# A change to a kernel

A Trainium2 kernel in raw Bass for eight cores. Each change is traced through the code before it is run; then its result is given, and at the end why.

## The inputs

From the reference program:

~~~python
D_MODEL = 1024
BATCH = 8
SEQ = 2048
DEPTH = 1
D_CONF = D_MODEL // 2
D_SC = D_MODEL // 2
GROUP = 128
CONF_KERNEL = 31
SC_KERNEL = 3
N_BRANCH = 2
D_FF = int(math.ceil(8 * D_MODEL / 3 / 256) * 256)
D_IN = 2 * D_CONF + 3 * D_SC + N_BRANCH * D_MODEL
RMS_EPS = 1e-6
LN_EPS = 1e-5
kernel_name = "hybrid_conformer_shortconv_gated_adaln_block"
def setup_inputs(seed: int = 0) -> dict:
    key = jax.random.key(seed)
    ks = jax.random.split(key, 24)
    L, D = DEPTH, D_MODEL
    n = lambda k, shape, s: (jax.random.normal(k, shape, jnp.float32) * s)
    return {
        "x": n(ks[0], (BATCH, SEQ, D), 1.0),
        "c": n(ks[1], (BATCH, D), 1.0),
        "w_ada": n(ks[2], (L, D, 6 * D), 0.3 * D ** -0.5),
        "b_ada": n(ks[3], (L, 6 * D), 0.02),
        "norm1_g": 1.0 + n(ks[4], (L, D), 0.02),
        "w_in": n(ks[5], (L, D, D_IN), D ** -0.5),
        "b_glu": n(ks[6], (L, 2 * D_CONF), 0.02),
        "conf_dw_w": n(ks[7], (L, CONF_KERNEL, D_CONF), CONF_KERNEL ** -0.5),
        "conf_dw_b": n(ks[8], (L, D_CONF), 0.02),
        "conf_ln_g": 1.0 + n(ks[9], (L, D_CONF), 0.02),
        "conf_ln_b": n(ks[10], (L, D_CONF), 0.02),
        "conf_w_out": n(ks[11], (L, D_CONF, D), D_CONF ** -0.5),
        "conf_b_out": n(ks[12], (L, D), 0.02),
        "sc_dw_w": n(ks[13], (L, SC_KERNEL, D_SC), SC_KERNEL ** -0.5),
        "sc_w_out": n(ks[14], (L, D_SC, D), D_SC ** -0.5),
        "b_gate": n(ks[15], (L, N_BRANCH * D), 0.02),
        "w_o": n(ks[16], (L, D, D), D ** -0.5),
        "norm2_g": 1.0 + n(ks[17], (L, D), 0.02),
        "w_gu": n(ks[18], (L, D, 2 * D_FF), D ** -0.5),
        "w_down": n(ks[19], (L, D_FF, D), D_FF ** -0.5),
        "final_g": 1.0 + n(ks[20], (D,), 0.02),
    }
~~~

## The kernel

This version passes the check below. Parts that the changes do not touch are left out, as marked.

~~~python
from contextlib import ExitStack
import numpy as np
import concourse.bass as bass
import concourse.mybir as mybir
from concourse.bass_utils import run_bass_kernel_spmd
F32 = mybir.dt.float32
BF16 = mybir.dt.bfloat16
ALU = mybir.AluOpType
AF = mybir.ActivationFunctionType
NCORES = 8
S = 2048
TU = 512
NR = 4
KD = 8
KF = 22
NV = 260
# ... lines 17 to 21 left out
C_BADA, C_G1, C_BGLU, C_DWB, C_LNG, C_LNB, C_CBO, C_BGATE, C_G2, C_GF, C_DWW, C_SCW, C_EPSR, C_EPSL = (
    0, 48, 56, 64, 68, 72, 76, 84, 100, 108, 116, 244, 256, 257)
NARENA = 53200
O_XS, O_H, O_VEC, O_CST, O_MOD, O_GM, O_BP, M = 0, 65536, 98304, 99344, 100176, 100368, 100432, 100480
SLOT = {"A": M, "B": M + 8192, "C": M + 65536, "D": M + 73728, "CWO": M + 97536, "SWO": M + 49280, "E": M + 41088}
UW, XW, CW = 32 + S, 520, 2 + S
O_U, O_X, O_ST, O_C32, O_CBF, O_CSQ, O_MEAN, O_SQV2, O_RSTD2 = 0, 16640, 33280, 41472, 49664, 53760, 57856, 59904, 61952
O_S, O_V, O_T1, O_SIG = M + 64768, M + 81152, M + 57472, M + 97536
O_WADA, O_RS1, O_JUNK = M + 64768, M + 101632, (M + 105728, M + 49280)
O_XST = (M + 16384, M + 32768, O_X, O_S)
O_CVP, O_GCS, O_ACC = M + 16384, M + 32896, M + 36992
# ... lines 33 to 44 stand in the diff
        self.known, self.noted, self.count = {}, {}, {}
    def again(self):
# ... lines 47 to 51 left out
    def at(self, *key):
        return self.known[key] if self.known else ("mm", 0)
# ... lines 54 to 56 left out
    def wait_ge(self, sem, n):
        if self.had.get(sem, 0) < n:
            self.had[sem] = n
            self.e.wait_ge(self.sems[sem], n)
def _order():
    s = []
    pend = []
    bg = {"dma": 0, "dot": 0}
# ... lines 65 to 85 left out
    def bg_dma():
        if bg["dma"] < NBG:
            s.append(("bg_dma", bg["dma"]))
            bg["dma"] += 1
    def bg_start():
        s.append(("bg_c",))
        for _ in range(NRING):
            bg_dma()
    def bg_step():
        if bg["dot"] < NBG:
            s.append(("bg_dot", bg["dot"]))
            bg["dot"] += 1
# ... lines 98 to 104 stand in the diff
            s.append(("glu", j, r))
    u(2, 0)
# ... lines 107 to 112 left out
    s.extend([("xsh", 0), ("stap",)])
# ... lines 114 to 137 left out
    s.extend([("load", "w4", 0, "CWO"), ("load", "w8", 5, "A")])
    conv(3)
    bg_start()
    for r in range(NR):
# ... lines 142 to 146 left out
    for m in range(KD):
        for r in range(NR):
            s.append(("gate", m, r))
            bg_step()
# ... lines 151 to 157 stand in the diff
        n = place["n"]
        if n < len(loads) - 4:
            s.append(("load",) + loads[n] + ("CDAB"[n % 4],))
# ... lines 161 to 192 stand in the diff
        elif r == 1:
# ... lines 194 to 201 stand in the diff
    def nothing():
        pass
# ... lines 204 to 225 left out
    def group(h, q):
        s.append(("dga", h, q))
        if q < 3:
            s.extend(sums(h, q + 1))
        s.append(("dgb", h, q))
        s.extend([("sqf", 2 * h + 1, 2 * q + 1), ("sqf", 2 * h + 1, 2 * q), ("sqf", 2 * h, 2 * q), ("sqf", 2 * h, 2 * q + 1)])
    def ffn(h, rest):
        todo = []
        for j in range(22):
            if j in (12, 18, 20):
                todo.extend(pairs(h, {12: 0, 18: 1, 20: 2}[j]))
            if j == 19:
                todo.extend(sums(h, 0))
            if j in (10, 12) and h == 1:
                s.append(("back", (j - 10) // 2))
            for r in (2 * h, 2 * h + 1):
                gu(j, r)
                if j == 0 and h == 1:
# ... lines 244 to 249 stand in the diff
                    if todo:
                        s.append(todo.pop(0))
# ... lines 252 to 259 stand in the diff
        next_load()
    ffn(1, [("out", 0, k) for k in range(KD)] + [("out", 1, k) for k in range(KD)])
    for q in range(4):
        group(1, q)
    rest = [("out", f, k) for f in (3, 2) for k in range(KD)]
    for m in range(KD):
        s.extend([("dt", m), ("sqf", 4, m)])
        if m < 2:
            s.append(("stf", 3 - m))
        elif m == 2:
            s.extend([("sm", 0), ("sm", 1)])
# ... lines 271 to 298 left out
SC_W8 = (2, 3, 4)
SEMS = (
# ... lines 301 to 312 stand in the diff
    din = lambda n, s: nc.dram_tensor(n, s, F32, kind="ExternalInput").ap()
    xc_d = din("xc", [NR, 128, KD * TU])
    cb_d = din("cb", [128, 1024])
    wada_d = din("wada", [128, 48 * 1024])
    vecs_d = din("vecs", [128, NV])
# ... lines 318 to 323 left out
    with ExitStack() as st:
        arena = st.enter_context(nc.sbuf_tensor("arena", [128, NARENA], F32))
        ps = st.enter_context(nc.psum_tensor("ps", [128, 8 * TU], F32))
        sems = {n: st.enter_context(nc.semaphore("s_" + n)) for n in SEMS}
        def f32ap(off, n):
            assert off % 4 == 0 and off + 4 * n <= NARENA * 4, (off, n)
            return arena[:, off // 4: off // 4 + n]
# ... lines 331 to 333 left out
        def ring32(off, n, size=TU):
            return [f32ap(off + i * size * 4, size) for i in range(n)]
        xs = f32ap(O_XS, KD * S)
        hbuf = bfap(O_H, KD * S)
        vecs = f32ap(O_VEC, NV)
        cst = bfap(O_CST, 416)
        mod, gm, bp1 = f32ap(O_MOD, 48), f32ap(O_GM, 16), f32ap(O_BP, 8)
        ident32, ones_d, ones_c = cst[:, 0:32], cst[:, 128:256], cst[:, 256:384]
        slot = {k: bfap(v, 4096) for k, v in SLOT.items()}
        slot.update({"H%d" % i: bfap(O_HW + i * 5632, 2816) for i in range(4)})
        upad, xsh, stap = bfap(O_U, 4 * UW), bfap(O_X, 16 * XW), bfap(O_ST, 128 * 32)
        sbuf_s, vbuf, mixed = bfap(O_S, 4 * S), bfap(O_V, 4 * S), bfap(O_MIX, KD * S)
        c32, cbf, csq = f32ap(O_C32, 4 * TU), bfap(O_CBF, 4 * TU), bfap(O_CSQ, 4 * TU)
        mean_sb, sqv2, rstd2 = f32ap(O_MEAN, TU), f32ap(O_SQV2, TU), f32ap(O_RSTD2, TU)
        t1, sig, rs1 = ring32(O_T1, 2), ring32(O_SIG, 2), ring32(O_RS1, 2)
        wada, cact = ring32(O_WADA, NWR, 2048), f32ap(O_CBF, 1024)
# ... lines 350 to 352 left out
        cvp, gcs, acc = [f32ap(O_CVP + i * 8256, CW) for i in range(2)], ring32(O_GCS, 2), ring32(O_ACC, 2)
        gsb, gy = ring32(O_GSB, 2), ring32(O_GY, 2)
# ... lines 355 to 361 stand in the diff
        tsum = [[bfap(o, NP * NH[h]).rearrange("p (j t) -> p j t", t=NH[h]) for o in O_T[h]] for h in range(2)]
        wsum = [[[bfap(o, NP * 128) for o in b] for b in O_S4[h]] for h in range(2)]
        sq4 = [bfap(O_H + i * 512, 256) for i in range(KD)]
        otileb = ring32(O_OT, NOTB, NH[1])
        m1t, u2t, yt = [f32ap(O_M1[h], NH[h]) for h in range(2)], f32ap(O_U2, TU), f32ap(O_Y, TU)
        xhalf = xs[:, KD * 2 * TU:].rearrange("p (k t) -> p k t", t=2 * TU)
        sg, otile = ring32(O_SG, 2), ring32(O_OT, NOT)
        bank = [ps[:, b * TU:(b + 1) * TU] for b in range(8)]
        def vcol(c):
            return vecs[:, c:c + 1]
# ... lines 372 to 390 left out
        at = book.at
        def sig_of(sem, *keys):
            book.note(sem, 1, keys)
            return sems[sem], 1
        def landed(sem, *keys):
            book.note(sem, 16, keys)
            return sems[sem], 16
# ... lines 398 to 400 left out
        def _(e):
# ... lines 402 to 416 left out
            def group(out, pairs, *keys):
                n = len(pairs)
                for i, (lt, rh) in enumerate(pairs):
                    mm = e.matmul(out, lhsT=lt, rhs=rh, start=(i == 0), stop=(i == n - 1))
                mm.then_inc(*done(*keys))
# ... lines 422 to 450 left out
            def u_unit(j, r):
# ... lines 452 to 455 left out
                group(next_bank(("ub", j, r)), w8(s, blk, r), ("ub", j, r))
                group(next_bank(("ua", j, r)), w8(s, blk + 1, r), ("ua", j, r))
            def conv(j, r):
# ... lines 459 to 465 left out
                                      rhs=xsh[:, g * XW + 8 - m: g * XW + 8 - m + TU], start=(m == 0), stop=(m == 7))
# ... lines 467 to 479 stand in the diff
                wait_h(r)
                group(next_bank((kind, j, r)), w8(SC_SLOT[n // 4], n % 4, r), (kind, j, r))
            def gate(m, r):
# ... lines 483 to 486 left out
                group(next_bank(("ga", m, r)), w8(s, blk, r), ("ga", m, r))
# ... lines 488 to 498 left out
                group(out, [(slot["SWO"][:, kt * 1024 + m * 128: kt * 1024 + (m + 1) * 128], tile(vbuf, kt, r))
                            for kt in range(4)], ("gsc", m, r))
            def wo(m, r):
                out = next_bank(("wo", m, r))
                w.wait_ge(*at("w8", 9 + m // 4))
                for kt in range(KD):
                    w.wait_ge(*at("mix", kt, r))
                group(out, [(slot["AB"[m // 4]][:, kt * 512 + (m % 4) * 128: kt * 512 + (m % 4 + 1) * 128], tile(mixed, kt, r))
# ... lines 507 to 515 stand in the diff
                w.wait_ge(*at(*key))
                wait_h(r, "h2")
                group(next_bank(("gg", j, r)), w8(s, blk, r), ("gg", j, r))
                group(next_bank(("gv", j, r)), w8(s, blk + 1, r), ("gv", j, r))
# ... lines 520 to 533 left out
            def pair_a(h, q):
                s1, s2, s3, s4 = wsum[h][q % 2]
# ... lines 536 to 542 stand in the diff
                w.wait_ge(*at("ff", 20, 2 * h))
                w.wait_ge(*at("ff", 20, 2 * h + 1))
# ... lines 545 to 552 left out
            def pair_b(h, q):
                s4 = wsum[h][q % 2][3]
                w.wait_ge(*at("u2", h, q))
# ... lines 556 to 616 left out
        def _(e):
# ... lines 618 to 712 left out
            def bg_silu():
                w.wait_ge(*at("bg_c"))
                e.activation(out=cactG, in_=cactG, func=AF.Silu).then_inc(*sig_of("bg_silu", ("cactG",)))
            def gate(m, r):
                n = m * NR + r
                w.wait_ge(*at("mm_ga", m, r))
                if n > 0:
                    w.wait_ge(*at("gy", (n - 1) // NR, (n - 1) % NR))
# ... lines 721 to 725 left out
                if n > 0:
                    w.wait_ge(*at("mix", (n - 1) // NR, (n - 1) % NR))
                e.activation(out=gsb[1], in_=psum("gb", m, r), func=AF.Sigmoid, bias=vcol(C_BGATE + 8 + m)).then_inc(
                    *sig_of("gate_sig", ("sgb", m, r), ("freed", "gb", m, r)))
            def squares(name, x_key, mm_old, r):
                for k in range(KD):
# ... lines 732 to 734 left out
                    e.activation(out=sq2[k], in_=xk(k, r), func=AF.Square).then_inc(*sig_of("square_a", (name, r, k)))
# ... lines 736 to 743 left out
            def h2(r, k):
                if k % 2 == 0:
                    w.wait_ge(*at("tmp", r, k))
                    w.wait_ge(*at("gm2"))
                    w.wait_ge(*at("mm_gb", 7, r))
                    e.activation(out=hk(k, r), in_=tmpn[0], func=AF.Identity, bias=mod[:, 24 + k:25 + k], scale=gm[:, 8 + k:9 + k]).then_inc(
                        *sig_of("h_act", ("h2", r, k)))
            def gu(j, r):
# ... lines 752 to 758 left out
                    w.wait_ge(*at("xdn", 7, 0))
                e.activation(out=sg[i], in_=psum("gg", j, r), func=AF.Silu).then_inc(
# ... lines 761 to 767 stand in the diff
                w.wait_ge(*at("xdn", k, f))
                if f == 4:
                    dst = sq4[k]
                elif k != CHAIN[f][0]:
# ... lines 772 to 778 left out
                    dst = sqx[i]
                else:
                    dst = total[f % 2]
# ... lines 782 to 784 left out
                e.activation(out=dst[:, 0:n], in_=xf(k, f), func=AF.Square).then_inc(*sig_of("square_a", ("sqf", f, k)))
# ... lines 786 to 800 left out
            def store_last(q):
                for k in (2 * q, 2 * q + 1):
# ... lines 803 to 811 stand in the diff
                    opening()
                elif kind in ("glu", "u"):
# ... lines 814 to 834 left out
                elif kind == "bg_c":
                    bg_silu()
                elif kind == "gate":
                    gate(*a)
                elif kind == "sq2":
                    squares("sq2", ("xwo",), ("mm_st2", a[0] - 1) if a[0] else None, a[0])
                elif kind == "st2":
                    rstd_n("st2", a[0], ("xn", a[0] - 2, 7) if a[0] > 1 else None)
                elif kind == "h2":
# ... lines 844 to 851 stand in the diff
                    pair_copy(*a)
                elif kind == "stf":
# ... lines 854 to 858 left out
        def _(e):
# ... lines 860 to 862 left out
            def sq1_tile(k, r):
# ... lines 864 to 866 left out
                e.tensor_tensor(out=sq1[k], in0=xstk(k, r), in1=xstk(k, r), op=ALU.mult).then_inc(*sig_of("square_d", ("sq1", r, k)))
            def dot_pair(k):
# ... lines 869 to 873 left out
                e.scalar_tensor_tensor(out=junk[1], in0=wada[i][:, 1024:2048], scalar=1.0, in1=cact, op0=ALU.mult, op1=ALU.mult,
                                       accum_out=mod[:, 8 + k:9 + k]).then_inc(*sig_of("dot", ("dot_sc", k)))
                w.wait_ge(*at("wada", k, 0))
                e.scalar_tensor_tensor(out=junk[0], in0=wada[i][:, 0:1024], scalar=1.0, in1=cact, op0=ALU.mult, op1=ALU.mult,
                                       accum_out=mod[:, k:k + 1]).then_inc(*sig_of("dot", ("dot_sh", k)))
            def xhat(k, r):
# ... lines 880 to 882 left out
                e.tensor_tensor(out=xstk(k, r), in0=xstk(k, r), in1=rs1[r % 2], op=ALU.mult).then_inc(*sig_of("xhat", ("xhat", r, k)))
            def h1_tile(k, r):
# ... lines 885 to 887 left out
                e.tensor_scalar(out=hk(k, r), in0=xstk(k, r), scalar1=gm[:, k:k + 1], scalar2=mod[:, k:k + 1],
                                op0=ALU.mult, op1=ALU.add).then_inc(*sig_of("h_dve", ("h1", r, k)))
            def opening():
                e.memset(mod, 0.0).then_inc(*sig_of("setup", ("mod0",)))
                w.wait_ge(*at("vecs"))
                e.tensor_scalar(out=bp1, in0=vecs[:, C_BADA + 8:C_BADA + 16], scalar1=1.0, scalar2=None, op0=ALU.add).then_inc(
# ... lines 894 to 906 left out
            def glu(j, r):
# ... lines 908 to 911 left out
                e.scalar_tensor_tensor(out=upad[:, j * UW + 32 + r * TU: j * UW + 32 + (r + 1) * TU], in0=psum("ua", j, r),
                                       scalar=vcol(C_BGLU + j), in1=sig[i], op0=ALU.add, op1=ALU.mult).then_inc(
                    *sig_of("u_out", ("u", j, r), ("freed", "ua", j, r)))
            def build_stap():
                o3 = stap.rearrange("p (q c) -> p q c", c=32)
                wj = vecs[:, C_DWW:C_DWW + 128]
                i3 = bass.AP(ident32.tensor, ident32.offset, [list(ident32.ap[0]), [0, 128], [1, 32]])
                w3 = bass.AP(wj.tensor, wj.offset, [list(wj.ap[0]), [1, 128], [0, 32]])
# ... lines 920 to 931 stand in the diff
                    w.wait_ge(*at("rstd2", r - 1))
                e.scalar_tensor_tensor(out=sqv2, in0=mean_sb, scalar=-1.0, in1=mean_sb, op0=ALU.mult, op1=ALU.mult).then_inc(
# ... lines 934 to 936 left out
                e.tensor_tensor(out=sqv2, in0=psum("m2", r), in1=sqv2, op=ALU.add).then_inc(
                    *sig_of("ln_dve", ("var", r), ("freed", "m2", r)))
            def ln_s(j, r):
# ... lines 940 to 944 left out
                e.tensor_tensor(out=t1[i], in0=c32[:, j * TU:(j + 1) * TU], in1=mean_sb, op=ALU.subtract).then_inc(
# ... lines 946 to 948 left out
                e.tensor_tensor(out=t1[i], in0=t1[i], in1=rstd2, op=ALU.mult).then_inc(*sig_of("ln_dve", ("t1b", j, r)))
            def sc_v(j, r):
# ... lines 951 to 961 left out
                e.tensor_tensor(out=cv[:, 2 + r * TU: 2 + (r + 1) * TU], in0=psum("sc_v", j, r), in1=gcs[i], op=ALU.mult).then_inc(
                    *sig_of("sc_dve", ("cv_in", j, r), ("freed", "sc_v", j, r)))
            def sc_b(j, r):
# ... lines 965 to 967 left out
                e.scalar_tensor_tensor(out=acc[i], in0=cv[:, r * TU + 1: r * TU + 1 + TU], scalar=vcol(C_SCW + j * 3 + 1), in1=acc[i],
                                       op0=ALU.mult, op1=ALU.add).then_inc(*sig_of("sc_dve", ("acc1", j, r)))
                w.wait_ge(*at("acc1", j, r))
                e.scalar_tensor_tensor(out=acc[i], in0=cv[:, r * TU: r * TU + TU], scalar=vcol(C_SCW + j * 3), in1=acc[i],
                                       op0=ALU.mult, op1=ALU.add).then_inc(*sig_of("sc_dve", ("acc2", j, r)))
                w.wait_ge(*at("acc2", j, r))
                w.wait_ge(*at("mm_sc_b", j, r))
                e.tensor_tensor(out=tile(vbuf, j, r), in0=psum("sc_b", j, r), in1=acc[i], op=ALU.mult).then_inc(
                    *sig_of("sc_dve", ("v", j, r), ("freed", "sc_b", j, r)))
            def bg_dot(c):
                i = c % NRING
                w.wait_ge(*at("bg", c))
# ... lines 980 to 982 left out
                e.scalar_tensor_tensor(out=junkG, in0=ringG[i], scalar=1.0, in1=cactG, op0=ALU.mult, op1=ALU.mult,
# ... lines 984 to 990 stand in the diff
                                       op0=ALU.add, op1=ALU.mult).then_inc(*sig_of("bg_dve", ("gm2",)))
            def gate(m, r):
                n = m * NR + r
                i = r % 2
                w.wait_ge(*at("mm_gco", m, r))
                w.wait_ge(*at("sga", m, r))
                if n > 1:
                    w.wait_ge(*at("mix", (n - 2) // NR, (n - 2) % NR))
                e.scalar_tensor_tensor(out=gy[i], in0=psum("gco", m, r), scalar=vcol(C_CBO + m), in1=gsb[0], op0=ALU.add, op1=ALU.mult).then_inc(
                    *sig_of("gate_dve", ("gy", m, r), ("freed", "gco", m, r)))
                w.wait_ge(*at("mm_gsc", m, r))
                w.wait_ge(*at("sgb", m, r))
                e.tensor_tensor(out=gsb[1], in0=psum("gsc", m, r), in1=gsb[1], op=ALU.mult).then_inc(
# ... lines 1004 to 1007 left out
                e.tensor_tensor(out=tile(mixed, m, r), in0=gsb[1], in1=gy[i], op=ALU.add).then_inc(*sig_of("mix_out", ("mix", m, r)))
            def wo(m, r):
                w.wait_ge(*at("mm_wo", m, r))
                w.wait_ge(*at("xr", r))
                w.wait_ge(*at("mod2"))
                e.scalar_tensor_tensor(out=xk(m, r), in0=psum("wo", m, r), scalar=mod[:, 16 + m:17 + m], in1=xk(m, r),
                                       op0=ALU.mult, op1=ALU.add).then_inc(*sig_of("x_out", ("xwo", m, r), ("freed", "wo", m, r)))
            def h2(r, k):
                w.wait_ge(*at("rsst2", r))
                w.wait_ge(*at("xwo", k, r))
                if k % 2 == 1:
                    w.wait_ge(*at("gm2"))
                    if k > 1 or r > 0:
                        w.wait_ge(*at("h2", r if k > 1 else r - 1, k - 2 if k > 1 else 7))
                    e.scalar_tensor_tensor(out=tmpn[1], in0=xk(k, r), scalar=gm[:, 8 + k:9 + k], in1=rstdn[r % 2],
                                           op0=ALU.mult, op1=ALU.mult).then_inc(*sig_of("norm_dve", ("tmp", r, k), ("xn", r, k)))
                    w.wait_ge(*at("tmp", r, k))
                    w.wait_ge(*at("mm_gb", 7, r))
                    e.tensor_scalar(out=hk(k, r), in0=tmpn[1], scalar1=mod[:, 24 + k:25 + k], scalar2=None, op0=ALU.add).then_inc(
                        *sig_of("h_dve", ("h2", r, k)))
                else:
                    if k > 1 or r > 0:
                        w.wait_ge(*at("h2", r if k > 1 else r - 1, k - 2 if k > 1 else 6))
                    e.tensor_tensor(out=tmpn[0], in0=xk(k, r), in1=rstdn[r % 2], op=ALU.mult).then_inc(
                        *sig_of("norm_dve", ("tmp", r, k), ("xn", r, k)))
            def gu(j, r):
                i = n_gu["i"] % 2
                n_gu["i"] += 1
                w.wait_ge(*at("mm_gv", j, r))
                w.wait_ge(*at("sg", j, r))
# ... lines 1038 to 1059 stand in the diff
                t1, t2, t3 = [t[:, p0:p1, :] for t in tsum[h]]
                for j in range(2 * p0, 2 * p1):
# ... lines 1062 to 1064 left out
                if h == 0:
                    w.wait_ge(*at("spill", 2))
                    w.wait_ge(*at("spill", 3))
                else:
                    w.wait_ge(*at("ot", 1, 7))
                if i == 0:
                    e.tensor_tensor(out=t1, in0=b12, in1=b11, op=ALU.subtract).then_inc(*sig_of("t_out", ("tt", h, c, 0)))
                elif i == 1:
                    e.tensor_tensor(out=t3, in0=b22, in1=b12, op=ALU.subtract).then_inc(*sig_of("t_out", ("tt", h, c, 1)))
                elif i == 2:
                    w.wait_ge(*at("tt", h, c, 0))
                    e.tensor_tensor(out=t2, in0=b22, in1=t1, op=ALU.subtract).then_inc(*sig_of("t_out", ("tt", h, c, 2)))
                else:
                    w.wait_ge(*at("tt", h, c, 2))
                    e.tensor_tensor(out=b12, in0=b21, in1=t2, op=ALU.subtract).then_inc(*sig_of("t_out", ("tt", h, c, 3)))
            def weight_sum(h, q, i):
                s1, s2, s3, s4 = wsum[h][q % 2]
                a11, a12, a21, a22 = [wpart(h, 2 * q + mh, kh) for mh in range(2) for kh in range(2)]
# ... lines 1083 to 1087 left out
                    w.wait_ge(*at("mm_gv", 21, 1))
                elif q == 1:
# ... lines 1090 to 1096 stand in the diff
                    w.wait_ge(*at("mm_dg", 0, 3, 6))
                if i == 0:
                    e.tensor_tensor(out=s1, in0=a21, in1=a22, op=ALU.add).then_inc(*sig_of("s_sum", ("ss", h, q, 0)))
                elif i == 1:
                    w.wait_ge(*at("ss", h, q, 0))
                    e.tensor_tensor(out=s2, in0=s1, in1=a11, op=ALU.subtract).then_inc(*sig_of("s_sum", ("ss", h, q, 1)))
                elif i == 2:
                    w.wait_ge(*at("ss", h, q, 1))
                    e.tensor_tensor(out=s4, in0=a12, in1=s2, op=ALU.subtract).then_inc(*sig_of("s_sum", ("ss", h, q, 2)))
                else:
                    e.tensor_tensor(out=s3, in0=a11, in1=a21, op=ALU.subtract).then_inc(*sig_of("s_sum", ("ss", h, q, 3)))
            def gained_add(src, m, f, *keys):
                x = xf(m, f)
                e.scalar_tensor_tensor(out=x, in0=src, scalar=mod[:, 40 + m:41 + m], in1=x, op0=ALU.mult, op1=ALU.add).then_inc(*sig_of("part", *keys))
            def pair_a(h, q):
                n = NH[h]
                u2, y = u2t[:, 0:n], yt[:, 0:n]
                m, f = 2 * q, 2 * h
                if h == 0:
                    for r in (0, 1):
                        w.wait_ge(*at("xn", r, m + 1))
# ... lines 1118 to 1124 stand in the diff
                    w.wait_ge(*at("xdn", m - 1, f))
                else:
                    w.wait_ge(*at("ff", 21, 2 * h + 1))
                e.tensor_tensor(out=u2, in0=psum("db", h, q)[:, 0:n], in1=m1t[h], op=ALU.add).then_inc(*sig_of("part", ("u2", h, q)))
                w.wait_ge(*at("u2", h, q))
                w.wait_ge(*at("mm_dg", h, q, 2))
                e.tensor_tensor(out=y, in0=psum("dd", h, q)[:, 0:n], in1=u2, op=ALU.add).then_inc(
                    *sig_of("part", ("y", h, q), ("freed", "dd", h, q)))
# ... lines 1133 to 1152 left out
            def add(f, k):
# ... lines 1154 to 1160 left out
                if at_k < KD - 1:
                    e.tensor_tensor(out=total[f % 2][:, 0:n], in0=total[f % 2][:, 0:n], in1=sqx[i][:, 0:n], op=ALU.add).then_inc(
                        *sig_of("added", ("added", f, k)))
                else:
                    w.wait_ge(*(at("mm_stf", f - 2) if f > 1 else at("mm_wo", 7, 3)))
                    e.tensor_tensor(out=totalb[f % 2][:, 0:n], in0=total[f % 2][:, 0:n], in1=sqx[i][:, 0:n], op=ALU.add).then_inc(
                        *sig_of("added", ("added", f, k), ("total", f)))
            def final(f, k):
                n = PIECES[f][1]
                w.wait_ge(*at("rsstf", f))
                if f == 4:
                    w.wait_ge(*at("xg", k))
                    e.tensor_tensor(out=otile3[:, k * 256:(k + 1) * 256], in0=xf(k, 4), in1=rstdn[0][:, 0:256], op=ALU.mult).then_inc(
                        *sig_of("o_tile", ("ot", f, k)))
# ... lines 1175 to 1182 left out
                dst = otile[o] if f < 2 else otileb[o]
                e.scalar_tensor_tensor(out=dst[:, 0:n], in0=xf(k, f), scalar=vcol(C_GF + k), in1=rstdn[f % 2][:, 0:n],
                                       op0=ALU.mult, op1=ALU.mult).then_inc(*sig_of("o_tile", ("ot", f, k)))
            for t in ORDER:
# ... lines 1187 to 1215 left out
                elif kind == "gate":
# ... lines 1217 to 1232 stand in the diff
                    weight_sum(*a)
                elif kind == "dga":
# ... lines 1235 to 1239 left out
                elif kind == "sqf" and a[0] < 4 and a[1] != CHAIN[a[0]][0]:
                    add(*a)
# ... lines 1242 to 1244 left out
        def _(e):
# ... lines 1246 to 1249 left out
            def load(kind, i, s):
# ... lines 1251 to 1253 left out
                e.dma_start(out=slot[s][:, 0:n], in_=w_d[kind][i]).then_inc(*landed("d_" + s, (kind, i)))
            def gains(k):
                w.wait_ge(*at("dot_sc", k))
                w.wait_ge(*at("bp1"))
                e.tensor_scalar(out=gm[:, k:k + 1], in0=mod[:, 8 + k:9 + k], scalar1=bp1[:, k:k + 1], scalar2=vecs[:, C_G1 + k:C_G1 + k + 1],
                                op0=ALU.add, op1=ALU.mult).then_inc(*sig_of("modul", ("gm1", k)))
                w.wait_ge(*at("dot_sh", k))
                e.tensor_tensor(out=mod[:, k:k + 1], in0=mod[:, k:k + 1], in1=vecs[:, C_BADA + k:C_BADA + k + 1], op=ALU.add).then_inc(
                    *sig_of("modul", ("sh1", k)))
            def opening():
                e.dma_start(out=cst, in_=cst_d).then_inc(*landed("d_cst", ("cst",)))
# ... lines 1265 to 1269 left out
                w.wait_ge(*at("vecs"))
# ... lines 1271 to 1280 left out
            def h1_tile(k, r):
                w.wait_ge(*at("xhat", r, k))
                e.tensor_scalar(out=hk(k, r), in0=xstk(k, r), scalar1=gm[:, k:k + 1], scalar2=mod[:, k:k + 1],
                                op0=ALU.mult, op1=ALU.add).then_inc(*sig_of("h_pool", ("h1", r, k)))
# ... lines 1285 to 1317 left out
        def _(e):
# ... lines 1319 to 1324 left out
            def load_wada(k):
                i = k % NWR
                for h in (1, 0):
                    if k >= NWR:
                        w.wait_ge(*at("dot_sh" if h == 0 else "dot_sc", k - NWR))
                    e.dma_start(out=wada[i][:, h * 1024:(h + 1) * 1024], in_=wada_d[:, (k + 8 * h) * 1024:(k + 8 * h + 1) * 1024]).then_inc(
                        *landed("d_wada%d%d" % (i, h), ("wada", k, h)))
            def opening():
                e.dma_start(out=cact, in_=cb_d).then_inc(*landed("d_cb", ("cb",)))
                e.dma_start(out=vecs, in_=vecs_d).then_inc(*landed("d_vec", ("vecs",)))
# ... lines 1335 to 1349 left out
            def shifted(r):
# ... lines 1351 to 1359 left out
                for i in range(4):
                    for p in range(4):
                        c0 = 24 + r * TU - 8 * p
                        dst = xsh[32 * p:32 * p + 32, :].rearrange("p (j c) -> p j c", j=4)[:, :, i * XW:(i + 1) * XW]
                        src = upad[32 * i:32 * i + 32, :].rearrange("p (j c) -> p j c", j=4)[:, :, c0:c0 + XW]
                        e.dma_start(out=dst, in_=src).then_inc(*landed("d_xsh", ("xsh", r)))
            def bg_c():
                for r in range(NR):
                    w.wait_ge(*at("xsh", r))
                e.dma_start(out=cactG, in_=cb_d).then_inc(*landed("d_bgc", ("bg_c",)))
            def bg_dma(c):
                w.wait_ge(*at("mm_cv", 3, 3))
                if c >= NRING:
                    w.wait_ge(*at("bg_dot", c - NRING))
                e.dma_start(out=ringG[c % NRING], in_=wada_d[:, (16 + c) * 1024:(17 + c) * 1024]).then_inc(
                    *landed("d_bg%d" % (c % NRING), ("bg", c)))
# ... lines 1376 to 1382 stand in the diff
            def spill(r):
                w.wait_ge(*at("xn", r, 7))
                dst = xsp_d.rearrange("p (k t) -> p k t", k=KD)[:, :, (r - 2) * TU:(r - 1) * TU]
                e.dma_start(out=dst, in_=xhalf[:, :, (r - 2) * TU:(r - 1) * TU]).then_inc(*landed("d_sp", ("spill", r)))
            def back(i):
                w.wait_ge(*at("spill", 2))
                w.wait_ge(*at("spill", 3))
                w.wait_ge(*at("mm_dg", 0, 3, 6))
# ... lines 1391 to 1407 stand in the diff
                n_ot["i"] = n_ot["i"] + 1 if (f, k) != (1, 7) else 0
                w.wait_ge(*at("ot", f, k))
                src = otile[o] if f < 2 else otileb[o]
                e.dma_start(out=outT3[:, k, c0:c0 + n], in_=src[:, 0:n]).then_inc(*landed("d_ot%d" % o, ("stored", f, k)))
            def store_last(q):
                for k in (2 * q, 2 * q + 1):
                    w.wait_ge(*at("ot", 4, k))
                e.dma_start(out=outT3[:, 2 * q:2 * q + 2, 3 * TU + 256:4 * TU],
                            in_=otile3[:, q * 512:(q + 1) * 512].rearrange("p (k t) -> p k t", k=2)).then_inc(*landed("d_last%d" % q, ("last", q)))
            for t in ORDER:
# ... lines 1418 to 1424 left out
                elif kind == "bg_dma":
# ... lines 1426 to 1435 stand in the diff
                    back(*a)
# ... lines 1437 to 1460 left out
def _prep(x, c, w_ada, b_ada, norm1_g, w_in, b_glu, conf_dw_w, conf_dw_b, conf_ln_g, conf_ln_b, conf_w_out,
# ... lines 1462 to 1466 left out
    vecs = np.zeros((128, NV), np.float32)
# ... lines 1468 to 1529 left out
~~~

## The check

Each version is built for the chip and then run in the instruction-level simulator with its race detector on. The run must end, and the outputs must be finite and agree with the reference within bounds. A version can fail by a data race, a semaphore race, a deadlock, NaN or inf, wrong values, a read of memory that it has not written, or a refusal by the build. The simulator fills memory that was never written with NaN and refuses most reads of bytes that still belong to an earlier tile.

## Change 1, to the kernel above

~~~diff
--- before.py
+++ after.py
@@ -33,12 +33,12 @@
 O_MIX, O_GSB, O_GY = M + 16384, M + 57472, M + 105728
 O_AB, O_SG, O_OT, O_OT3 = M + 16384, M + 81920, M + 102400, 0
 O_N2, O_N2SQ, O_SUMB = M + 94208, M + 86016, M + 61440
-O_HW, O_CF = O_H + 10240, M + 102400
+O_HW = O_H + 10240
 O_T = ((32768, 44032, 55296), (0, 8448, 16896))
 O_S4 = (((O_OT, O_OT + 2816, O_OT + 5632, O_N2 + 4096), (O_H + 1024, O_H + 3840, O_H + 6656, O_H + 9472)),
         ((O_H, O_H + 2816, O_H + 5632, O_N2 + 4096), (O_OT, O_OT + 2816, O_OT + 5632, 25344)))
 O_M1, O_U2, O_Y = (O_H + 12288, O_H + 8448), O_SG, O_SG + 2048
-NBG, NRING = 24, 7
+NBG, NRING = 32, 6
 NWR, NOT, NOTB = 4, 4, 6
 class Book:
     def __init__(self):
@@ -98,7 +98,9 @@
             bg_dma()
             if bg["dot"] == NBG:
                 s.append(("bg_end",))
-                s.extend([("xr", r) for r in range(NR)])
+                s.extend([("xr", r) for r in range(2)])
+            elif bg["dot"] in (14, 22):
+                s.append(("xr", 2 + bg["dot"] // 20))
     s.append(("open",))
     for r in range(2):
         for j in range(2):
@@ -151,7 +153,6 @@
         if m in (1, 3, 5):
             s.append(("load", "w8", 7 + m // 2, "AB"[(m // 2) % 2]))
     s.extend([("load", "w8", 10, "B"), ("load", "w8", 11, "C"), ("load", "w8", 12, "D")])
-    gt = {"init": False, "tick": 0, "dot": 0, "dma": 0, "fin": False}
     loads = [(k + sfx, i) for sfx in ("", "b") for (k, n0, n1) in (("w8", 11, 22), ("wd", 0, 8)) for i in range(n0, n1)]
     place = {"n": 2}
     def next_load():
@@ -161,32 +162,10 @@
         if n == len(loads) - 5:
             s.extend([("load",) + loads[n + 1 + i] + ("H%d" % i,) for i in range(4)])
         place["n"] += 1
-    def gt_dma():
-        if gt["dma"] < 16:
-            s.append(("gt_dma", gt["dma"]))
-            gt["dma"] += 1
-    def gt_step():
-        if not gt["init"]:
-            gt["init"] = True
-            s.append(("gt_c",))
-            gt_dma()
-            gt_dma()
-            return
-        gt["tick"] += 1
-        if gt["tick"] < 3 or gt["tick"] % 2 == 0:
-            return
-        if gt["dot"] < 16:
-            s.append(("gt_dot", gt["dot"]))
-            gt["dot"] += 1
-            gt_dma()
-        elif not gt["fin"]:
-            gt["fin"] = True
-            s.append(("gt_end",))
     def gu(j, r):
         s.append(("gu", j, r))
         if j % 2 == 1 and r % 2 == 1:
             next_load()
-        gt_step()
     def wo(r, after):
         if r == 0:
             o = [(m, 0) for m in range(4)] + [(m, 1) for m in range(4)] + [(m, 0) for m in range(4, KD)]
@@ -194,8 +173,10 @@
             o = [(m, 1) for m in range(4, KD)]
         else:
             o = [(m, r) for m in range(KD)]
-        for (m, rr) in o:
+        for (i, (m, rr)) in enumerate(o):
             s.append(("wo", m, rr))
+            if r > 0 and i < 4:
+                s.append(("pr2", i, r - 1))
             if rr == 3 and m in (3, 7):
                 next_load()
             after()
@@ -244,6 +225,8 @@
                     s.append(("stf", r - 2))
                 elif rest:
                     s.append(rest.pop(0))
+                    if h == 0 and j < 3 and s[-1][2] in (1, 2, 3, 4) and s[-1][1] == 2:
+                        s.append(("pr2", s[-1][2] - 1, 3))
                     if s[-1][0] == "h2" and s[-1][2] == 7:
                         s.append(("spill", s[-1][1]))
                 for _ in range(1 if j < 20 else 2):
@@ -252,8 +235,6 @@
         assert not rest
         s.extend(todo + pairs(h, 3))
     ffn(0, [("h2", 2, k) for k in range(KD)] + [("st2", 3)] + [("h2", 3, k) for k in range(KD)])
-    while not gt["fin"]:
-        gt_step()
     for q in range(4):
         group(0, q)
         next_load()
@@ -301,12 +282,12 @@
     "mm", "d_cb", "d_vec", "d_cst", "d_x00", "d_x01", "d_x10", "d_x11", "d_x20", "d_x21", "d_x30", "d_x31",
     "d_w00", "d_w01", "d_w10", "d_w11", "d_A", "d_B", "d_C", "d_D", "d_E", "d_CWO", "d_SWO", "d_H0", "d_H1", "d_H2", "d_H3", "d_xsh",
     "d_wada00", "d_wada01", "d_wada10", "d_wada11", "d_wada20", "d_wada21", "d_wada30", "d_wada31",
-    "d_bgc", "d_bg0", "d_bg1", "d_bg2", "d_bg3", "d_bg4", "d_bg5", "d_bg6", "d_gtc", "d_gt0", "d_gt1", "d_xr0", "d_xr1", "d_xr2", "d_xr3",
+    "d_bgc", "d_bg0", "d_bg1", "d_bg2", "d_bg3", "d_bg4", "d_bg5", "d_xr0", "d_xr1", "d_xr2", "d_xr3",
     "d_ot0", "d_ot1", "d_ot2", "d_ot3", "d_ot4", "d_ot5", "d_last0", "d_last1", "d_last2", "d_last3", "added", "gained", "o_pool",
     "zeroed", "csilu", "setup", "square_a", "square_d", "rstd", "xhat", "dot", "modul", "h_act", "h_dve", "h_pool",
     "sigm", "u_out", "stap", "conv_act", "conv_bf", "ln_act", "ln_dve", "s_out", "gcopy", "sc_dve", "sc_act",
     "d_sp", "d_back0", "d_back1", "t_out", "s_sum", "first_a", "part",
-    "gate_sig", "gate_dve", "mix_out", "bg_silu", "bg_dve", "x_out", "norm_dve", "silu_g", "ff_out", "gt_silu", "gt_dve", "o_tile",
+    "gate_sig", "gate_dve", "mix_out", "bg_silu", "bg_dve", "x_out", "norm_dve", "silu_g", "ff_out", "o_tile",
 )
 def emit(book):
     nc = bass.Bass("TRN2", target_bir_lowering=False)
@@ -355,7 +336,6 @@
         cactG, junkG, ringG = f32ap(0, 1024), f32ap(4096, 1024), ring32(8192, NRING, 1024)
         sq2 = [bfap(O_N2SQ + i * 1024, TU) for i in range(8)]
         rstdn, tmpn = ring32(O_N2, 2), ring32(O_N2 + 4096, 2)
-        cactF, ringF, modh2 = f32ap(O_CF, 1024), ring32(O_CF + 4096, 2), f32ap(O_CF + 8192, 16)
         abuf = bfap(O_AB, 22 * 2 * TU)
         sqx, total, totalb = ring32(O_N2SQ, 2), ring32(O_N2SQ + 4096, 2), [bfap(O_SUMB + i * 1024, TU) for i in range(2)]
         otile3 = f32ap(O_OT3, 8 * 256)
@@ -467,13 +447,13 @@
                 mm.then_inc(*done(("cv", j, r)))
             def ln_a(r):
                 out = take(6, ("mu", r))
-                for j in range(4):
-                    w.wait_ge(*at("cbf", j, r))
-                group(out, [(ones_c, cbf[:, j * TU:(j + 1) * TU]) for j in range(4)], ("mu", r))
+                for i in range(2):
+                    w.wait_ge(*at("cbf", i, r))
+                group(out, [(ones_c, cbf[:, i * TU:(i + 1) * TU]) for i in range(2)], ("mu", r))
                 out = take(7, ("m2", r))
-                for j in range(4):
-                    w.wait_ge(*at("csq", j, r))
-                group(out, [(ones_c, csq[:, j * TU:(j + 1) * TU]) for j in range(4)], ("m2", r))
+                for i in range(2):
+                    w.wait_ge(*at("csq2", i, r))
+                group(out, [(ones_c, csq[:, 2 * i * TU:(2 * i + 1) * TU]) for i in range(2)], ("m2", r))
             def sc_part(kind, q, j, r):
                 n = j * 3 + q
                 w.wait_ge(*at("w8", SC_W8[n // 4]))
@@ -507,9 +487,9 @@
                             for kt in range(KD)], ("wo", m, r))
             def stat(name, src, r):
                 out = take(6, (name, r))
-                for k in range(KD):
-                    w.wait_ge(*at(src, r, k))
-                group(out, [(ones_d, sq2[k]) for k in range(KD)], (name, r))
+                for i in range(4):
+                    w.wait_ge(*at("pr2", i, r))
+                group(out, [(ones_d, sq2[2 * i]) for i in range(4)], (name, r))
             def gu(j, r):
                 key = ("w8" if r < 2 else "w8b", 11 + j // 2)
                 s, blk = SLOT_OF[key], (j % 2) * 2
@@ -536,7 +516,7 @@
                 t1, t2, t3 = tsum[h]
                 w.wait_ge(*at(("wd", "wdb")[h], 2 * q))
                 w.wait_ge(*at(("wd", "wdb")[h], 2 * q + 1))
-                w.wait_ge(*at("gt2"))
+                w.wait_ge(*at("mod2"))
                 for j in range(20):
                     for nh in range(2):
                         w.wait_ge(*at("ff", j, 2 * h + nh))
@@ -761,7 +741,7 @@
                     *sig_of("silu_g", ("sg", j, r), ("freed", "gg", j, r)))
             def pair_copy(h, q):
                 w.wait_ge(*at("mm_dg", h, q, 0))
-                w.wait_ge(*(at("u2", h, q - 1) if q else at("gt2")))
+                w.wait_ge(*(at("u2", h, q - 1) if q else at("mod2")))
                 e.activation(out=m1t[h], in_=psum("da", h, q)[:, 0:NH[h]], func=AF.Identity).then_inc(*sig_of("first_a", ("m1", h, q)))
             def square_f(f, k):
                 n = PIECES[f][1]
@@ -803,9 +783,6 @@
                     w.wait_ge(*at("ot", 4, k))
                 e.dma_start(out=outT3[:, 2 * q:2 * q + 2, 3 * TU + 256:4 * TU],
                             in_=otile3[:, q * 512:(q + 1) * 512].rearrange("p (k t) -> p k t", k=2)).then_inc(*landed("d_last%d" % q, ("last", q)))
-            def gt_c():
-                w.wait_ge(*at("gt_c"))
-                e.activation(out=cactF, in_=cactF, func=AF.Silu).then_inc(*sig_of("gt_silu", ("cactF",)))
             for t in ORDER:
                 kind, a = t[0], t[1:]
                 if kind == "open":
@@ -844,8 +821,6 @@
                     h2(*a)
                 elif kind == "gu":
                     gu(*a)
-                elif kind == "gt_c":
-                    gt_c()
                 elif kind == "sqf":
                     square_f(*a)
                 elif kind == "dga":
@@ -920,12 +895,22 @@
                 w.wait_ge(*at("cst"))
                 e.tensor_tensor(out=o3, in0=i3, in1=w3, op=ALU.mult).then_inc(*sig_of("stap", ("stap",)))
             def conv(j, r):
+                if j % 2 == 0:
+                    return
+                i = j // 2
                 w.wait_ge(*at("c32", j, r))
                 if r > 0:
                     w.wait_ge(*at("mm_mu", r - 1))
                 else:
                     w.wait_ge(*at("dot_sh", KD - 1))
-                e.tensor_copy(out=cbf[:, j * TU:(j + 1) * TU], in_=c32[:, j * TU:(j + 1) * TU]).then_inc(*sig_of("conv_bf", ("cbf", j, r)))
+                e.tensor_tensor(out=cbf[:, i * TU:(i + 1) * TU], in0=c32[:, (j - 1) * TU:j * TU], in1=c32[:, j * TU:(j + 1) * TU],
+                                op=ALU.add).then_inc(*sig_of("conv_bf", ("cbf", i, r)))
+                w.wait_ge(*at("csq", j, r))
+                lo = csq[:, (j - 1) * TU:j * TU]
+                e.tensor_tensor(out=lo, in0=lo, in1=csq[:, j * TU:(j + 1) * TU], op=ALU.add).then_inc(*sig_of("conv_bf", ("csq2", i, r)))
+            def pair_sq2(i, r):
+                w.wait_ge(*at("sq2", r, 2 * i + 1))
+                e.tensor_tensor(out=sq2[2 * i], in0=sq2[2 * i], in1=sq2[2 * i + 1], op=ALU.add).then_inc(*sig_of("square_d", ("pr2", i, r)))
             def ln_a(r):
                 w.wait_ge(*at("mean", r))
                 if r > 0:
@@ -984,7 +969,7 @@
                                        accum_out=mod[:, 16 + c:17 + c]).then_inc(*sig_of("bg_dve", ("bg_dot", c)))
             def bg_end():
                 w.wait_ge(*at("bg_dot", NBG - 1))
-                e.tensor_tensor(out=mod[:, 16:40], in0=mod[:, 16:40], in1=vecs[:, C_BADA + 16:C_BADA + 40], op=ALU.add).then_inc(
+                e.tensor_tensor(out=mod[:, 16:48], in0=mod[:, 16:48], in1=vecs[:, C_BADA + 16:C_BADA + 48], op=ALU.add).then_inc(
                     *sig_of("bg_dve", ("mod2",)))
                 w.wait_ge(*at("mod2"))
                 e.scalar_tensor_tensor(out=gm[:, 8:16], in0=mod[:, 32:40], scalar=1.0, in1=vecs[:, C_G2:C_G2 + 8],
@@ -1038,22 +1023,6 @@
                 w.wait_ge(*(at("mm_dg", 0, 3, 6) if r > 1 else at("mm_wo", 7, 3)))
                 e.tensor_tensor(out=ff(j, r), in0=psum("gv", j, r), in1=sg[i], op=ALU.mult).then_inc(
                     *sig_of("ff_out", ("ff", j, r), ("freed", "gv", j, r)))
-            def gt_zero():
-                e.memset(modh2, 0.0).then_inc(*sig_of("gt_dve", ("modh0",)))
-            def gt_dot(c):
-                h, i = c % 2, c % 2
-                w.wait_ge(*at("gt", c))
-                w.wait_ge(*at("cactF"))
-                w.wait_ge(*(at("gt_dot", c - 1) if c else at("modh0")))
-                e.scalar_tensor_tensor(out=bank[7], in0=ringF[i], scalar=1.0, in1=cactF[:, h * 512:(h + 1) * 512], op0=ALU.mult, op1=ALU.mult,
-                                       accum_out=modh2[:, c:c + 1]).then_inc(*sig_of("gt_dve", ("gt_dot", c)))
-            def gt_end():
-                mh = modh2.rearrange("p (n h) -> p n h", h=2)
-                w.wait_ge(*at("gt_dot", 15))
-                e.tensor_tensor(out=mod[:, 40:48], in0=mh[:, :, 0], in1=mh[:, :, 1], op=ALU.add).then_inc(*sig_of("gt_dve", ("gt_e",)))
-                w.wait_ge(*at("gt_e"))
-                e.tensor_tensor(out=mod[:, 40:48], in0=mod[:, 40:48], in1=vecs[:, C_BADA + 40:C_BADA + 48], op=ALU.add).then_inc(
-                    *sig_of("gt_dve", ("gt2",)))
             def pair_sum(h, c, i):
                 p0, p1 = TCUT[c]
                 b11, b12, b21, b22 = [fpair(h, kh, nh, p0, p1) for kh in range(2) for nh in range(2)]
@@ -1090,7 +1059,7 @@
                     for k in range(4, KD):
                         w.wait_ge(*at("stored", 1, k))
                 elif h == 0:
-                    w.wait_ge(*at("gt2"))
+                    w.wait_ge(*at("mod2"))
                     w.wait_ge(*at("h2", 3, 6))
                     w.wait_ge(*at("h2", 3, 7))
                 else:
@@ -1118,7 +1087,7 @@
                 else:
                     w.wait_ge(*at("back", 0))
                     w.wait_ge(*at("back", 1))
-                w.wait_ge(*at("gt2"))
+                w.wait_ge(*at("mod2"))
                 w.wait_ge(*at("m1", h, q))
                 w.wait_ge(*at("mm_dg", h, q, 1))
                 if q:
@@ -1217,16 +1186,12 @@
                     gate(*a)
                 elif kind == "wo":
                     wo(*a)
+                elif kind == "pr2":
+                    pair_sq2(*a)
                 elif kind == "h2":
                     h2(*a)
                 elif kind == "gu":
                     gu(*a)
-                elif kind == "gt_c":
-                    gt_zero()
-                elif kind == "gt_dot":
-                    gt_dot(*a)
-                elif kind == "gt_end":
-                    gt_end()
                 elif kind == "tt":
                     pair_sum(*a)
                 elif kind == "ss":
@@ -1376,7 +1341,8 @@
             def x_again(r):
                 w.wait_ge(*at("t1b", 3, 3))
                 w.wait_ge(*at("mm_m2", 3))
-                w.wait_ge(*at("mod2"))
+                if r < 2:
+                    w.wait_ge(*at("mod2"))
                 dst = xs[:, r * 4096:(r + 1) * 4096] if r < 2 else xhalf[:, :, (r - 2) * TU:(r - 1) * TU]
                 src = xc_d[r] if r < 2 else xc_d[r].rearrange("p (k t) -> p k t", k=KD)
                 e.dma_start(out=dst, in_=src).then_inc(*landed("d_xr%d" % r, ("xr", r)))
@@ -1391,17 +1357,6 @@
                 n = 4 * 2 * TU
                 e.dma_start(out=xs[:, KD * 2 * TU + i * n:KD * 2 * TU + (i + 1) * n], in_=xsp_d[:, i * n:(i + 1) * n]).then_inc(
                     *landed("d_back%d" % i, ("back", i)))
-            def gt_c():
-                w.wait_ge(*at("gm2"))
-                w.wait_ge(*at("mix", 7, 3))
-                w.wait_ge(*at("mm_gco", 7, 3))
-                e.dma_start(out=cactF, in_=cb_d).then_inc(*landed("d_gtc", ("gt_c",)))
-            def gt_dma(c):
-                n, h, i = 40 + c // 2, c % 2, c % 2
-                if c >= 2:
-                    w.wait_ge(*at("gt_dot", c - 2))
-                e.dma_start(out=ringF[i], in_=wada_d[:, n * 1024 + h * 512: n * 1024 + (h + 1) * 512]).then_inc(
-                    *landed("d_gt%d" % i, ("gt", c)))
             def store(f, k):
                 c0, n = PIECES[f]
                 o = n_ot["i"] % (NOT if f < 2 else NOTB)
@@ -1426,10 +1381,6 @@
                     bg_dma(*a)
                 elif kind == "xr":
                     x_again(*a)
-                elif kind == "gt_c":
-                    gt_c()
-                elif kind == "gt_dma":
-                    gt_dma(*a)
                 elif kind == "spill":
                     spill(*a)
                 elif kind == "back":
~~~

### Trace

**Step 1. Diff in order.**
- Constants: `O_CF` is gone; `NBG, NRING` goes from 24, 7 to 32, 6.
- `bg_step`: `xr` 0 and 1 stay after `bg_end`; `xr` 2 and 3 move to dots 14 and 22.
- The `gt` machinery goes from the order and from every engine, with `d_gtc`, `d_gt0`, `d_gt1`, `d_bg6`, `gt_silu`, `gt_dve`, `cactF`, `ringF` and `modh2`.
- `wo` and `ffn` emit `pr2`.
- PE `ln_a` takes two operands per statistic; `stat` takes four, after `pr2`.
- DVE `conv` adds pairs into `cbf` and `csq`; `pair_sq2` is new.
- `bg_end` covers `mod[:, 16:48]`; `gt2` waits become `mod2`.
- `x_again` keeps `mod2` only for r < 2.

**Step 2. Ring bytes.** `ringG = ring32(8192, NRING, 1024)`: slot 5 is 28672 to 32768, so the ring ends at 32768. `cactG` is 0 to 4096 and `junkG` 4096 to 8192. `xhalf` starts at 8·2·512·4 = 32768. With seven slots it would have reached 36864. Early `xr` 2 and 3 therefore miss ring, junk and `cactG` entirely. `xr` 0 and 1 fill 0 to 32768 and still wait for `mod2`, which follows `bg_dot` 31.

**Step 3. What else lives in 32768 to 65536 when `xr` 2 starts?** The `xsh` tail (to 33280), `stap` (to 41472), `c32`, `cbf`, `csq`, `mean_sb`, `sqv2` and `rstd2` (to 64000). `x_again` waits `t1b(3,3)` and `mm_m2(3)`. PE reads `xsh` and `stap` in the convolutions and `cbf` in `mu`, all issued before `m2`; the Trainium skill's TensorE page says matmuls complete in program order, so `mm_m2(3)` covers them. DVE reads of `c32`, `mean_sb` and `rstd2` end at `t1b(3,3)`, which reads `t1[i]` already made from `c32`. ACT's read of `sqv2` precedes `rstd2(3)`, needed by `t1b`. The `csq` readers are `csq2`, awaited by `m2`, and `m2` itself. These two waits order every listed access before the DMA.

**Step 4. Could the early `xr` jam the SP queue?** At dot 14, `bg_dma` was called first, so 6 + 14 = 20 chunks are ahead of `xr` 2. 14//20 = 0 gives r = 2; 22//20 = 1 gives r = 3. The printed calls of `bg_step` sit in the gate loop, after the layer-norm loop, where `t1b(3,3)` is already earlier on DVE. Whether lines 142 to 146 also step is left out. With 32 gates alone, dot reaches 32 on gate (7,3), so `bg_end` still comes before the first `wo`. The `if` sits inside `dot < NBG`, hence fires once.

**Step 5. Indices of the longer background.** `accum_out=mod[:, 16 + c:17 + c]`, c = 0, 24, 31, gives columns 16, 40, 47 of 48; all were cleared by `e.memset(mod, 0.0)`. The source `wada_d[:, (16 + c) * 1024:...]` ends at 48·1024, the declared width. The bias slice `C_BADA + 16` to `+48` ends at `C_G1` = 48. Slot semaphores are `d_bg0` to `d_bg5`, and all remain in `SEMS`. `bg_dma(c)` waits `bg_dot(c-6)`, so one increment is pending per slot semaphore.

**Step 6. Waits that left with `gt`.** `gt_c` waited `gm2`, `mix(7,3)` and `mm_gco(7,3)`, the last because M+102400 upward overlaps CWO (M+97536 to M+105728). Does a sum into `O_OT` now beat the last read of CWO? The h = 0 branch of `weight_sum` that held `gt2` also waits `h2(3,6)` and `h2(3,7)`. Those need `rsst2(3)`, which needs `mm_st2(3)`, issued on PE after `mm_wo` of piece 3 and so after `gco(7,3)`. The order holds through that chain. `gy` at M+105728 is read by `mix` on DVE, and `mm_wo` waits on `mix`. Bank 7 merely loses a DVE writer. `mod[:, 40:48]` is complete at `mod2`, on which `pair_a` waits before `gained_add`.

**Step 7. Layer-norm pairs.** For j = 0 and 2 `conv` returns; j = 1 gives i = 0 and j = 3 gives i = 1. It adds `c32` tiles j-1 and j into `cbf` tile i, after `c32(j,r)`; tile j-1 is earlier in ACT's FIFO, and a `conv_act` count for j would include it. PE reads `cbf` 0 and 1, waiting `("cbf", i, r)`, and `csq` slots 0 and 2 after `csq2`. `csq` j-1 is rewritten in place at the same address, so the overlap is exact. Overwriting `cbf` waits `mm_mu(r-1)`. ACT's reuse of `csq` must already respect `mm_m2(r-1)`, which now follows the DVE read; that ACT wait is in left-out lines. The four-tile sum is unchanged in value apart from rounding.

**Step 8. `sq2` pairs.** `pair_sq2(i, r)` waits `("sq2", r, 2i+1)`; `squares` signs `square_a` for each k in ACT order, so 2i is included. It writes `sq2[2i]`, and `stat` reads tiles 0, 2, 4, 6 after `("pr2", i, r)`. The next `squares` waits `("mm_st2", r-1)`, which follows all four `pr2`, so tile 2i+1 is not overwritten while DVE reads it. All operands are bf16 SBUF tiles on the same partitions, legal for a DVE add.

**Step 9. Is each `pr2` emitted once and early enough?** `wo(1)` has four items, m = 4 to 7, so i = 0 to 3 give `pr2(0..3, 0)`; `wo(2)` and `wo(3)` give pieces 1 and 2. Piece 3 comes from `ffn(0)`: two pops per j, so j = 0 pops `h2(2,0)` and `h2(2,1)`, j = 1 pops k = 2, 3, j = 2 pops k = 4, 5. k = 1 to 4 give `pr2(0..3, 3)`.

Would `s[-1][2]` fail on the two-element `("st2", 3)`? It is pop 8, at j = 4, and `j < 3` short-circuits. The following test for k = 7 sees a `pr2` with third element 3, harmless.

**Step 10. Deadlock through `st2`.** PE's `st2(3)` at j = 4 comes after the `pr2(.,3)` of j ≤ 2. `sq2(3)` on ACT waits `mm_st2(2)`, fed by `pr2(.,2)`, issued within `wo(3)`. For pieces 0 to 2 the position of `st2` is in left-out lines; `rest` beginning with `h2(2,...)` fits `st2(r-1)` following `wo(r)`, which makes no cycle.

**Step 11. Precision.** `pr2` and `csq2` round one more bf16 sum of positive squares, a relative error of some 0.4% per pair at most, averaged over many terms. `cbf` rounds a pair sum once. Neither approaches a gross numerical error.

**Step 12. Weighing.** No printed line leaves an access unordered, an index out of range or a signal without its wait. The riskiest new access is the early `xr` 2 and 3 DMA into the layer-norm scratch, closed by `w.wait_ge(*at("t1b", 3, 3))` with `mm_m2(3)` and by the ring now ending at 32768. The residual risk is the unprinted place of `st2` and of extra `bg_step` calls. The version is expected to pass.

Verdict before the run: it passes the check (chance of passing: 86 in 100).

### Result

The version failed with a semaphore race.

~~~text
SemaphoreRace: DVE (I-7474) waits for semaphore $183 s_d_sp >= 16, which can be met by SP (I-8531) (incremented it to 16) and also by SP (I-8533) (incremented it to 32): on hardware the wait may pass after either.
~~~

## Trying a fix

DVE's wait for `s_d_sp` >= 16 is `at("spill", 2)` in `pair_sum`. SP's two `spill` DMAs, I-8531 and I-8533, each add 16 to that one semaphore. `spill(3)` waits only `xn(3,7)`, which says nothing of the landing of `spill(2)`, so its increments can fill the count of 16. In `ffn(0)` they are queued at j = 3 and j = 8, before the first `pair_sum` at j = 12. The removed `gt_dma` calls stood between them on SP; their `gt_dot` waits likely supplied the missing order, through DMAs queued behind `spill(2)`. A repair can order the second spill after the first one's completion. A wait on SP before `spill(3)` does so for `pair_sum` and for the equal wait in `back`, without touching either reader.

~~~diff
--- before.py
+++ after.py
@@ -1348,4 +1348,6 @@
                 e.dma_start(out=dst, in_=src).then_inc(*landed("d_xr%d" % r, ("xr", r)))
             def spill(r):
+                if r == 3:
+                    w.wait_ge(*at("spill", 2))
                 w.wait_ge(*at("xn", r, 7))
                 dst = xsp_d.rearrange("p (k t) -> p k t", k=KD)[:, :, (r - 2) * TU:(r - 1) * TU]
~~~

With the wait, I-8533 is issued only after all 16 increments of I-8531, so the count of 16 has one meaning for DVE and for SP. `spill(2)` depends only on `xn(2,7)`, which precedes `xn(3,7)` on DVE, so no cycle arises, and no count or space changes. The remaining risk is a second race hidden behind this one, in the pair sums or in another order that the `gt` DMAs supplied; the printed lines show none. Chance of passing: 84 in 100.

The patched version passed the check.

The run confirms that waiting on `spill(2)` before `spill(3)` removes the race and that no second fault was hidden behind it; the patched version was not run on a chip. The patch cures the fault with real order on SP, but gives up the overlap of the two spills and holds whatever SP queues after them. Giving each spill its own semaphore would avoid both.

## Why change 1 failed

An increment that a wait does not count is safe when ordered after the wait or after the increments it counted. Before, `gt(5)` followed `spill(2)` on SP, and `gt_dma(7)`, ahead of `spill(3)`, waited for `gt_dot(5)`, which waited for `gt(5)`. The Trainium skill's DMA page gives the strongly ordered semaphore writes behind this; that the detector credits them is inferred. On a chip (not run) the sums look unharmed: both spills are awaited before any write. The patch is then not needed for the values; it makes the count of 16 mean that `spill(2)` has landed.

The trace in hindsight. Step 6 went wrong. Under "Waits that left with `gt`" it listed only the three waits in `gt_c` and the uses of `gt2`. It never listed `w.wait_ge(*at("gt", c))` in `gt_dot`, a DVE wait on SP DMAs issued among the spills, nor the SP wait for `gt_dot` in `gt_dma`. It weighed the removed waits only by the bytes they name.

Running the removed `gt_step` by hand would have shown dots at ticks 3, 5, and so on: `gt_dot(5)` and `gt_dma(7)` fall at j = 6, between `spill(2)` at j = 3 and `spill(3)` at j = 8. No step visited `spill`, where two DMAs share `d_sp` and readers wait for the intermediate count. Step 5 made that very check for the `d_bg` slots.

Step 12's forecast of a pass was therefore wrong: it weighed memory accesses, indices and missing signals, not ambiguous counts, and it placed the remaining risk in unprinted lines, while the shared `d_sp` stands in printed ones.

To carry over. When a change deletes a stream of DMAs and the waits on them, check every other semaphore that several DMAs share: a wait for its intermediate count may have been made safe only by the deleted DMAs and waits.
